# A change to a kernel

A Trainium2 kernel in Tile. Each change is traced through the code before it is run; then its result is given, and at the end why.

## The inputs

From the reference program:

~~~python
D_MODEL = 1024
BATCH = 1
SEQ = 1024
DEPTH = 1
EPS = 1e-6
POOL_WINDOWS = (2, 4, 8, 16)
N_POOL_GROUPS = len(POOL_WINDOWS)
POOL_WIDTH = D_MODEL // 2
POOL_GC = POOL_WIDTH // N_POOL_GROUPS
HEAD_DIM = 64
N_Q_HEADS = (D_MODEL // 2) // HEAD_DIM
N_KV_HEADS = 2
GROUP = N_Q_HEADS // N_KV_HEADS
ATTN_WIDTH = N_Q_HEADS * HEAD_DIM
KV_WIDTH = N_KV_HEADS * HEAD_DIM
WINDOW = 128
BLOCK = 128
NEG_INF = -1e30
ROPE_THETA = 500000.0
ROT_DIM = HEAD_DIM // 4
N_BRANCHES = 2
GATE_WIDTH = N_BRANCHES * D_MODEL
IN_SPLITS = (POOL_WIDTH, POOL_WIDTH + ATTN_WIDTH, POOL_WIDTH + ATTN_WIDTH + KV_WIDTH,
             POOL_WIDTH + ATTN_WIDTH + 2 * KV_WIDTH)
IN_WIDTH = POOL_WIDTH + ATTN_WIDTH + 2 * KV_WIDTH + GATE_WIDTH
D_FF = 4 * D_MODEL
kernel_name = "hybrid_pool_swa_sink_gated_block"
_drawn_inputs = setup_inputs
def setup_inputs(seed: int = 0) -> dict:
    key = jax.random.key(seed)
    ks = jax.random.split(key, 16)
    nrm = jax.random.normal
    f32 = jnp.float32
    def gain(k):
        return 1.0 + 0.1 * nrm(k, (DEPTH, D_MODEL), f32)
    return {
        "x": nrm(ks[0], (BATCH, SEQ, D_MODEL), f32),
        "g_mix_pre": gain(ks[1]),
        "w_in": nrm(ks[2], (DEPTH, D_MODEL, IN_WIDTH), f32) * D_MODEL ** -0.5,
        "b_in": 0.02 * nrm(ks[3], (DEPTH, IN_WIDTH), f32),
        "w_pool": nrm(ks[4], (DEPTH, N_POOL_GROUPS, POOL_GC, POOL_GC), f32) * POOL_GC ** -0.5,
        "pool_scale": 1.0 + 0.1 * nrm(ks[5], (DEPTH, POOL_WIDTH), f32),
        "attn_sinks": 0.5 * nrm(ks[6], (DEPTH, N_Q_HEADS), f32),
        "w_branch_pool": nrm(ks[7], (DEPTH, POOL_WIDTH, D_MODEL), f32) * POOL_WIDTH ** -0.5,
        "w_branch_attn": nrm(ks[8], (DEPTH, ATTN_WIDTH, D_MODEL), f32) * ATTN_WIDTH ** -0.5,
        "w_out": nrm(ks[9], (DEPTH, D_MODEL, D_MODEL), f32) * D_MODEL ** -0.5,
        "g_mix_post": gain(ks[10]),
        "g_mlp_pre": gain(ks[11]),
        "w_up": nrm(ks[12], (DEPTH, D_MODEL, D_FF), f32) * D_MODEL ** -0.5,
        "w_down": nrm(ks[13], (DEPTH, D_FF, D_MODEL), f32) * D_FF ** -0.5,
        "g_mlp_post": gain(ks[14]),
    }
def setup_inputs(seed=0):
    import zlib
    import numpy as np
    out = dict(_drawn_inputs(seed))
    spreads = {}
    factors = {'b_in': 3.3, 'attn_sinks': 8.0}
    for name, (base, spread) in spreads.items():
        noise = np.random.default_rng([zlib.crc32(name.encode()), seed]).standard_normal(out[name].shape)
        drawn = base * np.exp(spread * noise) if base else spread * noise
        out[name] = __import__('jax').numpy.asarray(drawn.astype(out[name].dtype))
    for name, factor in factors.items():
        out[name] = (out[name] * factor).astype(out[name].dtype)
    return out
~~~

## The kernel

This version passes the check below. Parts that the changes do not touch are left out, as marked.

~~~python
import numpy as np
from contextlib import ExitStack
import concourse.bass as bass
import concourse.tile as tile
from concourse import mybir
from concourse._compat import with_exitstack
F32 = mybir.dt.float32
F32R = mybir.dt.float32r
AF = mybir.ActivationFunctionType
ALU = mybir.AluOpType
AX = mybir.AxisListType
P = 128
S = 1024
D = 1024
NT = S // P
NK = D // P
EPS = 1e-6
NEG = -1e30
WINDOWS = (2, 4, 8, 16)
NH = 8
HD = 64
ROT = 16
THETA = 500000.0
F = 4096
NF = F // P
HEAD_ORDER = (0, 4, 1, 5, 2, 6, 3, 7)
PASSES = ((0, 0), (0, 1), (1, 0))
C_ID = 0
C_MASK = C_ID + P
C_COS = C_MASK + 2 * P
C_SIN = C_COS + NT * 8
C_CNT = C_SIN + NT * 8
C_N = C_CNT + 16
V_G = 0
V_BU = V_G + 8
V_BG = V_BU + 4
V_PS = V_BG + 16
V_GM = V_PS + 4
V_N = V_GM + 8
@with_exitstack
def block_kernel(ctx: ExitStack, tc, xt, x, consts, vecs, sinks, b_qkv, g_post, g_mlp_post,
                 w_qkv, w_u, w_g, w_pool, w_bp, w_ba, w_o, w_up, w_dn, x1_dram, spill, y_dram, wbp_dram, f_dram, r_dram, out):
    nc = tc.nc
    act, dve, pool, pe = nc.scalar, nc.vector, nc.gpsimd, nc.tensor
    cp = ctx.enter_context(tc.tile_pool(name="cp", bufs=1))
    bcp = ctx.enter_context(tc.tile_pool(name="bcp", bufs=2))
    st = ctx.enter_context(tc.tile_pool(name="st", bufs=3))
    wp = ctx.enter_context(tc.tile_pool(name="wp", bufs=6))
    sp = ctx.enter_context(tc.tile_pool(name="sp", bufs=3))
    psa_pool = tc.tile_pool(name="psa", bufs=1, space=bass.MemoryType.PSUM)
    psum = {"pool": psa_pool.__enter__(), "bufs": {"sc": 1, "at": 3, "mm": 3}}
    z_dram, u_dram = (spill[i:j] for i, j in ((0, 16), (16, 20)))
    cnt = [0]
    def nm(s):
        cnt[0] += 1
        return f"{s}_{cnt[0]}"
    def stage(shape):
        return st.tile([P] + shape, F32, tag="st", name=nm("st"))
    def wslot(shape):
        return wp.tile([P] + shape, F32R, tag="wh", name=nm("wh"))
    yp_pool = tc.tile_pool(name="yy", bufs=4, side="right")
    yy = yp_pool.__enter__()
    ga_ = ctx.enter_context(tc.tile_pool(name="ga", bufs=6))
    ap_pool = tc.tile_pool(name="ap", bufs=1)
    ap_ = ap_pool.__enter__()
    def at(tag, bufs, shape, dt=F32):
        return ap_.tile([P] + shape, dt, tag=tag, name=nm(tag), bufs=bufs)
    def bank(tag, shape=None):
        return psum["pool"].tile([P] + (shape or [512]), F32, tag=tag, name=nm(tag), bufs=psum["bufs"][tag])
    def small(n=8, tag="sm"):
        return sp.tile([P, n], F32, tag=tag, name=nm(tag))
    def flat(t):
        return t.rearrange("p a b -> p (a b)")
    def f32(ap):
        return ap.bitcast(F32)
    def split(hi, lo, src, eng=dve, first=None):
        if first is None:
            act.copy(hi, src)
        else:
            first.tensor_copy(hi, src)
        eng.tensor_tensor(lo, src, f32(hi), ALU.subtract)
# ... lines 82 to 96 left out
    ROOT_D = D ** -0.5
# ... lines 98 to 114 left out
    cst = cp.tile([P, C_N], F32, name="cst")
    vec = cp.tile([P, V_N], F32, name="vec")
    ssq = cp.tile([P, NT], F32, name="ssq")
    ms1 = cp.tile([P, NT], F32, name="ms1")
    eps_y = cp.tile([P, NT], F32, name="eps_y")
    cp.tile([P, 40], F32, name="room")
    snk = cp.tile([P, NH], F32, name="snk")
    nsnk = cp.tile([P, NH], F32, name="nsnk")
    r1 = cp.tile([P, NT], F32, name="r1")
    eps = cp.tile([P, 1], F32, name="eps")
    dve.memset(eps, EPS)
    pad = sp.tile([P, 32], F32, name="pad", bufs=1)
    dve.memset(pad, NEG)
    ws_first = stage([768])
    nc.scalar.dma_start(ws_first[:, :512], w_qkv[0][:, :512])
    warm = small(1, "warm")
    act.activation(warm, eps, AF.Identity)
    ident = cst[:, C_ID:C_ID + P]
    from_prev = cst[:, C_MASK:C_MASK + P].bitcast(mybir.dt.uint32)
    own_t = cst[:, C_MASK + P:C_MASK + 2 * P]
    neg = pad[:, :1]
    def bcast(src, n):
        t = bcp.tile([P, 1024], F32, tag="bc", name=nm("bc"))
        nc.sync.dma_start(t[:, :n], src.unsqueeze(0).broadcast_to([P, n]))
        return t
    xpool = tc.tile_pool(name="xp", bufs=16, side="right", reuse_waits="tile")
    xp = xpool.__enter__()
    xs_ = []
    wq, wkv = [], []
    zeros = xp.tile([P, 2, 512], F32R, tag="x", name="zeros")
    dve.memset(f32(zeros[:, 0, :]), 0.0)
    def mm_q(n, k, bq):
        for j, (xh, h) in enumerate(PASSES):
            pe.matmul(bq, xs_[k][n // 4][:, xh, n % 4 * P:(n % 4 + 1) * P], wq[k][:, h, :],
                      start=k == 0 and j == 0, stop=k == NK - 1 and j == 2)
    def bkv_of(n):
        return bkv[n // 2 * 2][:, n % 2, :] if n < 4 else bkv[n][:, 0, :]
    def mm_kv(n, k, joint=False):
        for j, (xh, h) in enumerate(PASSES):
            pe.matmul(bkv_of(n), xs_[k][n // 4][:, xh, n % 4 * P:(n % 4 + 1) * P],
                      wkv[k // 2][:, h, k % 2, :], start=k == 0 and j == 0 and not (joint and n % 2),
                      stop=k == NK - 1 and j == 2 and not (joint and n % 2 == 0))
    bq01 = bank("sc", [2, 512])
    bq = {0: bq01[:, 0, :], 1: bq01[:, 1, :], 2: bank("mm"), 3: bank("mm")}
# ... lines 159 to 162 left out
    def token_square(n):
        t = at("s8", 3, [D])
        nc.sync.dma_start(t, x[n])
        act.activation(t, t, AF.Square, accum_out=ssq[:, n:n + 1])
    def cast_x(t, xs, gk, c, o):
        d = slice(c.start - o, c.stop - o)
        act.activation(t[:, 0, d], xs[:, c], AF.Identity, scale=gk)
        dve.scalar_tensor_tensor(t[:, 1, d], xs[:, c], gk, f32(t[:, 0, d]), ALU.mult, ALU.subtract)
    QUARTER, FIRST, SECOND = slice(0, 128), slice(0, 512), slice(512, 1024)
    REST = slice(128, 512)
    owed_x = []
    for k in range(NK):
        xs = at("s4", 4, [S])
        ws = stage([768]) if k else ws_first
        if k == 0:
            nc.sync.dma_start(vec, vecs)
# ... lines 179 to 187 left out
        if k < 2:
            owed_x.append((k, xs))
        elif k == 2:
            for k_, x_ in owed_x:
                nc.sync.dma_start(x_[:, SECOND], xt[k_][:, SECOND])
        halves_ = [xp.tile([P, 2, 512], F32R, tag="x", name=nm("x")) for _ in range(2)]
        gk = vec[:, V_G + k:V_G + k + 1]
        q = wslot([2, 512]) if k < 6 else ga_.tile([P, 2, 512], F32R, tag="ga", name=nm("wq"))
        if k % 2 == 0:
            wkv.append(ga_.tile([P, 2, 2, 256], F32R, tag="ga", name=nm("wkv")))
        kv = wkv[-1]
        xs_.append(halves_)
        if k == 0:
            split(q[:, 0, :], q[:, 1, :], ws[:, :512])
# ... lines 202 to 213 left out
        if k >= 2:
            token_square(k - 2)
        wq.append(q)
        for n in range(4):
            mm_q(n, k, bq[n])
# ... lines 219 to 231 left out
    def pre_qkv(n):
        tf = yy.tile([P, 1024], F32, tag="y", name=nm("y")) if n in (2, 3) else at("qkv", 3, [1024])
# ... lines 234 to 242 left out
        b = sp.tile([P, 10, 2, 8], F32, tag="rb", name=nm("rb"), bufs=1)
# ... lines 244 to 249 left out
    def split_v(src, tag, bufs):
        t = at(tag, bufs, [2, 2, HD], F32R)
        split(t[:, :, 0, :], t[:, :, 1, :], src, pool, pool)
        return t.rearrange("p a l d -> p a (l d)")
# ... lines 254 to 278 left out
    SCALE = HD ** -0.5
    def wide(ap):
        return ap.unsqueeze(1).unsqueeze(1).broadcast_to([P, 2, 2, P])
# ... lines 282 to 299 left out
    def score_prev(n, g):
        s4, other = prev.pop((n, g))
        dve.copy_predicated(s4, wide(from_prev), other)
    def softmax_max(n):
        s8 = scores[n].rearrange("p a b k -> p (a b) k")
        nmx, es, den = (sp.tile([P, NH], F32, tag=t, name=nm(t)) for t in ("nmx", "es", "den"))
        dve.tensor_reduce(nmx, s8, AX.X, ALU.max)
        dve.scalar_tensor_tensor(nmx, nmx, -SCALE, nsnk, ALU.mult, ALU.min)
        dve.tensor_tensor(es, snk, nmx, ALU.add)
        soft[n] = s8, nmx, es, den
    def softmax_exp(n, heads):
        s8, nmx, es, den = soft[n]
        if heads[0] == 0:
            act.activation(es, es, AF.Exp)
        for h in heads:
            act.activation(s8[:, h], s8[:, h], AF.Exp, scale=SCALE, bias=nmx[:, h:h + 1], accum_out=den[:, h:h + 1])
    def softmax_scale(n):
        s8, nmx, es, den = soft.pop(n)
        dve.tensor_tensor(den, den, es, ALU.add)
        dve.reciprocal(den, den)
        dve.tensor_tensor(s8, s8, den.unsqueeze(2).broadcast_to([P, NH, P]), ALU.mult)
    probs = {}
    def attend_t(n):
        s8 = scores.pop(n)
        pt = [at("s4", 4, [NH, P], F32R) for _ in range(2)]
        for kv in range(2):
            b = bank("at", [4, P])
            for m in range(4):
                pe.transpose(b[:, m], s8[:, kv, m], ident)
            split(*(t[:, 4 * kv:4 * kv + 4] for t in pt), b)
        probs[n] = pt, None
    def attend_own(n):
        if n:
            pt = probs[n][0]
            pc = [at("s4", 4, [NH, P], F32R) for _ in range(2)]
            for t, s in zip(pc, pt):
                dve.tensor_tensor(t, f32(s), own_t.unsqueeze(1).broadcast_to([P, NH, P]), ALU.mult)
            probs[n] = pt, pc
    def attend_v(n):
        pt, pc = probs.pop(n)
        yt = yy.tile([P, 2, 4, P], F32, tag="y", name=nm("yt"))
# ... lines 341 to 352 left out
    rb = bcp.tile([P, 1024], F32, tag="bc", name="rb_all")
    def make_rb():
        nc.sync.dma_start(r_dram.rearrange("n p -> p n"), r1)
        nc.sync.dma_start(rb, r_dram.rearrange("n p -> (n p)").unsqueeze(0).broadcast_to([P, S]))
    def load_w(src, shape):
        ws = stage(shape)
        nc.sync.dma_start(ws, src)
        hi, lo = wslot(shape), wslot(shape)
        split(hi, lo, ws)
        return hi, lo
    def mm_fm(bs, whi, wlo, rhs, nk):
        for k in range(nk):
            for th in range(2):
                for hl in range(2):
                    pe.matmul(bs[th], whi[:, k, :], rhs(k, hl, th), start=k == 0 and hl == 0, stop=False)
            for th in range(2):
                pe.matmul(bs[th], wlo[:, k, :], rhs(k, 0, th), start=False, stop=k == nk - 1)
    def xr(k, hl, th):
        return xs_[k][th][:, hl, :]
    OPERAND = {1: "B11", 2: "B21", 3: "B22", 4: "T4", 5: "T1", 6: "T2", 7: "T3"}
    class Pairs:
        def __init__(self, src, big, result, close_first, close0, close1):
            self.src, self.big, self.result = src, big, result
            self.close_first, self.close0, self.close1 = close_first, close0, close1
            self.X = {n: [None] * 4 for n in OPERAND.values()}
            self.raw, self.w, self.sums, self.f0, self.b1 = {}, {}, {}, {}, {}
        def sum_tile(self, p):
            return ga_.tile([P, 2, 4, P], F32, tag="ga", name=nm("ws"))
        def load(self, f, t=None):
            t = stage([NK, P]) if t is None else t
            nc.sync.dma_start(t, self.src[f])
            self.raw[f] = t
        def operand(self, p, i, place=None):
            r0, r1_ = self.raw[2 * p], self.raw.get(2 * p + 1)
            if i in (5, 6, 3):
                if p not in self.sums:
                    self.sums[p] = self.sum_tile(p)
                    dve.tensor_tensor(self.sums[p][:, 0], r1_[:, :4], r1_[:, 4:], ALU.add)
                src, s2 = self.sums[p][:, 0], self.sums[p][:, 1]
                if i == 6:
                    dve.tensor_tensor(s2, src, r0[:, :4], ALU.subtract)
                    src = s2
                elif i == 3:
                    src = r0[:, 4:]
                    dve.tensor_tensor(src, src, s2, ALU.subtract)
            elif i == 7:
                src = r0[:, :4]
                dve.tensor_tensor(src, r0[:, :4], r1_[:, :4], ALU.subtract)
            else:
                src = r0[:, :4] if i == 1 else r0[:, 4:] if i == 2 else r1_[:, 4:]
            if place is None:
                place = self.big if i in (5, 6, 7) and p else wslot
            t = place([2, 4, P])
            split(t[:, 0], t[:, 1], src)
            self.w[p, i] = t
        def prepare(self, p):
            self.load(2 * p)
            self.operand(p, 1)
            self.operand(p, 2)
        def mm(self, b, p, i, kts=range(4), after=False):
            w, xo = self.w[p, i], self.X[OPERAND[i]]
            for kt in kts:
                for j, (wh, xh) in enumerate(PASSES):
                    pe.matmul(b, w[:, wh, kt, :], xo[kt][:, xh, :], start=not after and kt == 0 and j == 0,
                              stop=kt == 3 and j == 2, skip_group_check=after)
        def m1(self, p, b, f=None):
            self.b1[p] = b
            self.mm(b, p, 1)
            self.f0[p] = self.result() if f is None else f
            act.copy(self.f0[p][:, 512:], b)
        def m2(self, p):
            b = self.b1.pop(p)
            self.mm(b, p, 2, after=True)
            self.close_first(self.f0[p][:, :512], b)
        def rest(self, p, f1, b6, b7, b5, done=(), then=None, b4=None):
            f0 = self.f0.pop(p)
            u2 = f0[:, 512:]
            if 6 not in done:
                self.mm(b6, p, 6)
            dve.tensor_tensor(u2, u2, b6, ALU.add)
            if p in self.b1:
                self.f0[p] = f0
                self.m2(p)
            if 7 not in done:
                self.mm(b7, p, 7)
            v7 = f1[:, 512:] if b4 is None else f1[:, :512]
            dve.tensor_tensor(v7, u2, b7, ALU.add)
            if then:
                then()
            self.mm(b5, p, 5)
            dve.tensor_tensor(f1[:, 512:], v7, b5, ALU.add)
            if b4 is None:
                self.mm(b7, p, 4, after=True)
                dve.tensor_tensor(f1[:, :512], u2, b7, ALU.add)
            else:
                self.mm(b4, p, 4)
                dve.tensor_tensor(v7, v7, b4, ALU.add)
            self.close1(2 * p + 1, f1)
            self.mm(b5, p, 3, after=True)
            dve.tensor_tensor(u2, u2, b5, ALU.add)
            self.close0(2 * p, f0)
    wu, wb = {}, {}
    late, todo = [], []
    def flush(todo):
        while todo:
            todo.pop(0)()
    def ar(shape):
        return ga_.tile([P] + shape, F32R, tag="ga", name=nm("ar"))
    def load_wb(gi):
        ws = flat(yy.tile([P, 2, 512], F32, tag="y", name=nm("wb")))
        nc.sync.dma_start(ws, w_bp[gi])
        def part(dj):
            if dj == 0:
                wb[gi] = wslot([D]), wslot([D])
            sl = slice(dj * 512, (dj + 1) * 512)
            hi, lo = (t[:, sl] for t in wb[gi])
            sc = vec[:, V_PS + gi:V_PS + gi + 1]
            act.activation(hi, ws[:, sl], AF.Identity, scale=sc)
            dve.scalar_tensor_tensor(lo, ws[:, sl], sc, f32(hi), ALU.mult, ALU.subtract)
        for dj in range(2):
            todo.append(lambda dj=dj: part(dj))
    def ripe():
        if todo and not held[0]:
            todo.pop(0)()
    def product(p, i):
# ... lines 478 to 486 left out
        if i == 1:
            gt.f0[p] = ga_.tile([P, S], F32, tag="ga", name=nm("f"))
# ... lines 489 to 493 left out
    def wb_half(gi, dj):
        if dj == 0:
            wt[gi] = ga_.tile([P, D], F32, tag="ga", name=nm("wt"))
# ... lines 497 to 506 left out
    wt, wpts, held = {}, [], [False]
    def x_tile(shape):
        return xp.tile([P] + shape, F32R, tag="x", name=nm("ws"))
    def others():
# ... lines 511 to 537 left out
        wpt = bcp.tile([P, 2, 4, P], F32R, tag="bc", name="wpt")
        wpts.append(wpt)
        todo.insert(0, lambda: split(wpt[:, 0], wpt[:, 1], wps))
        def ask(p):
            todo.append(lambda: gt.operand(p, 1, ar if p % 2 else wslot))
            todo.append(lambda: gt.operand(p, 2, x_tile if p < 6 else ar))
        gt.load(4)
        for p in range(8):
# ... lines 546 to 551 left out
            if p < 5:
                gt.load(2 * p + 6)
            if gi not in wb:
                flush(todo)
            yield from wb_half(gi, dj)
            yield from product(p, 2)
    def release():
        held[0] = False
        ripe()
    stream = others()
    owed = [0.0]
    def fill(t):
        owed[0] += t
        while owed[0] > 0:
            c = next(stream, None)
            if c is None:
                owed[0] = 0.0
                return
            owed[0] -= c
# ... lines 571 to 585 left out
    def y_place():
        return flat(yy.tile([P, 2, 512], F32, tag="y", name=nm("t")))
    def gate_close(m, f):
        act.activation(f, f, AF.Sigmoid, bias=vec[:, V_BG + m:V_BG + m + 1])
        nc.scalar.dma_start(z_dram[m], f)
    def gate_close0(m, f):
        gate_close1(m, f)
    def gate_close1(m, f):
        dve.tensor_tensor(f, f, rb, ALU.mult)
        gate_close(m, f)
    def gate_result():
        return flat(yy.tile([P, 2, 512], F32, tag="y", name=nm("z")))
    gt = Pairs([w_g[m] for m in range(16)] + [w_u[m] for m in range(4)], ar, gate_result, None, gate_close0, gate_close1)
    raw_x = {}
    def load_x(kt, place):
        for k in (kt, 4 + kt):
            t = place()
            nc.sync.dma_start(t, xt[k])
            raw_x.setdefault(kt, []).append(t)
    def build_gate(kt, place):
        ab = raw_x.pop(kt)
# ... lines 607 to 622 left out
    def u_sums(p):
        r0, r1_ = gt.raw[2 * p], gt.raw[2 * p + 1]
        t = gt.sums[p] = gt.sum_tile(p)
        dve.tensor_tensor(t[:, 0], r1_[:, :4], r1_[:, 4:], ALU.add)
        dve.tensor_tensor(t[:, 1], t[:, 0], r0[:, :4], ALU.subtract)
        dve.tensor_tensor(r0[:, :4], r0[:, :4], r1_[:, :4], ALU.subtract)
        dve.tensor_tensor(r0[:, 4:], r0[:, 4:], t[:, 1], ALU.subtract)
    def u_split(p, products, place):
        r0, r1_, t = gt.raw[2 * p], gt.raw[2 * p + 1], gt.sums[p]
        src = {6: t[:, 1], 7: r0[:, :4], 5: t[:, 0], 4: r1_[:, 4:], 3: r0[:, 4:]}
        for i in products:
            w = gt.w[p, i] = place([2, 4, P])
            split(w[:, 0], w[:, 1], src[i])
    LOW, HIGH = range(4), range(4, 8)
    with tc.manual_schedule(engines={mybir.EngineType.PE, mybir.EngineType.DVE, mybir.EngineType.Activation}):
# ... lines 638 to 668 left out
        for n in range(NT):
# ... lines 670 to 693 left out
            if n == 5:
                load_x(0, lambda: at("qkv", 3, [S]))
            elif n == 6:
                t0 = build_gate(0, lambda: xp.tile([P, 2, 512], F32R, tag="x", name=nm("T")))
                next(t0)
            elif n == 7:
                next(t0)
                gt.prepare(8)
                gt.load(17)
                load_x(1, y_place)
            held[0] = True
# ... lines 705 to 708 left out
        gt.load(19, ga_.tile([P, NK, P], F32, tag="ga", name=nm("wr")))
        fill(1e3)
        u_sums(8)
        u_split(8, (6, 7, 5), ar)
    ap_pool.__exit__(None, None, None)
    psa_pool.__exit__(None, None, None)
    psum["pool"] = ctx.enter_context(tc.tile_pool(name="ps", bufs=4, space=bass.MemoryType.PSUM,
                                                reuse_waits="tile"))
    psum["bufs"] = {"at": 4, "mm": 4}
    gp_pool = tc.tile_pool(name="gp", bufs=17, reuse_waits="tile")
    gp = gp_pool.__enter__()
    def g32(shape):
        return gp.tile([P] + shape, F32, tag="g", name=nm("g"))
    def gr(shape):
        return gp.tile([P] + shape, F32R, tag="g", name=nm("gr"))
    def u_close(p, f1, b6, b7, b5, b4):
        u2 = gt.f0[p][:, 512:]
        dve.tensor_tensor(u2, u2, b6, ALU.add)
        dve.tensor_tensor(f1[:, :512], u2, b7, ALU.add)
        dve.tensor_tensor(f1[:, 512:], f1[:, :512], b5, ALU.add)
        dve.tensor_tensor(f1[:, :512], f1[:, :512], b4, ALU.add)
        nc.scalar.dma_start(u_dram[2 * p - 15], f1)
    def u_last(p, b5):
        f0 = gt.f0.pop(p)
        dve.tensor_tensor(f0[:, 512:], f0[:, 512:], b5, ALU.add)
        nc.scalar.dma_start(u_dram[2 * p - 16], f0)
    def b32(shape):
        return bcp.tile([P] + shape, F32, tag="bc", name=nm("f"))
    with tc.manual_schedule(engines={mybir.EngineType.PE, mybir.EngineType.DVE, mybir.EngineType.Activation,
                                     mybir.EngineType.SP}):
        gt.m1(8, bank("mm"), b32([S]))
        load_x(2, lambda: g32([S]))
        u_sums(9)
        u_split(8, (4,), wslot)
        gt.m1(9, bank("mm"))
        u_split(9, (6, 7, 5), gr)
        u_split(9, (4,), wslot)
        for p in (8, 9):
            b = gt.b1.pop(p)
            gt.mm(b, p, 2, after=True)
            act.copy(gt.f0[p][:, :512], b)
        ub = {8: [bank("at") for _ in range(4)], 9: [bank("mm") for _ in range(4)]}
        def u_products(kt):
            for p in (8, 9):
                for i, b in zip((6, 7, 5, 4), ub[p]):
                    gt.mm(b, p, i, (kt,))
        u_products(0)
        for kt in (1, 2, 3):
            if kt == 1:
                load_x(3, y_place)
            for _ in build_gate(kt, lambda: gr([2, 512])):
                pass
            if kt == 1:
                for p in (8, 9):
                    u_split(p, (3,), wslot)
            elif kt == 2:
                gt.load(0)
                gt.load(1)
            u_products(kt)
        gt.operand(0, 6)
        uf = [gate_result() for _ in range(2)]
        u_close(8, uf[0], *ub[8])
        gt.f0[0] = gate_result()
        nc.sync.dma_start(gt.f0[0], z_dram[0])
        u_close(9, uf[1], *ub[9])
        gt.mm(ub[8][2], 8, 3, after=True)
        gt.operand(0, 7)
        gt.mm(ub[9][2], 9, 3, after=True)
        u_last(8, ub[8][2])
        gt.load(2)
        gt.load(3, g32([NK, P]))
        u_last(9, ub[9][2])
    asp = [[None, None], [None, None]]
    def load_attn():
        for kh in range(2):
            for th in range(2):
                ws = stage([2, 512])
                nc.sync.dma_start(ws, y_dram[th][:, 2 * kh:2 * kh + 2])
                hi = xp.tile([P, 2, 512], F32R, tag="x", name=nm("yahi"))
                lo = xp.tile([P, 2, 512], F32R, tag="x", name=nm("yalo"))
                split(hi, lo, ws)
                asp[th][kh] = (hi, lo)
    for p in range(8):
        if p + 1 < 8:
            gt.f0[p + 1] = gate_result()
            nc.sync.dma_start(gt.f0[p + 1], z_dram[2 * p + 2])
        if p > 1:
            gt.load(2 * p)
            gt.load(2 * p + 1, g32([NK, P]) if p > 2 else None)
        for i in (6, 7, 5, 4, 3) if p else (5, 4, 3):
            gt.operand(p, i)
        tag = "at" if p % 2 == 0 else "mm"
        gt.rest(p, gate_result(), bank(tag), bank(tag), bank(tag), then=load_attn if p == 7 else None,
                b4=None if p else bank("mm"))
    zg = {}
    def gate_pair(base, j):
        zg[base, j] = [g32([2, 512]) for _ in range(2)]
        for th, t in enumerate(zg[base, j]):
            nc.sync.dma_start(t, z_dram[base + 2 * j:base + 2 * j + 2, :, th * 512:(th + 1) * 512]
                              .rearrange("m p n -> p m n"))
    def branch(w, rhs, base, m):
        if m % 2 == 0:
            gate_pair(base, m // 2)
        z = zg[base, m // 2]
        whi, wlo = load_w(w, [4, P])
        bs = [bank("mm"), bank("mm")]
        mm_fm(bs, whi, wlo, rhs, 4)
        for th in range(2):
            dve.tensor_tensor(z[th][:, m % 2], z[th][:, m % 2], bs[th], ALU.mult)
    def pool_part(gi):
        u = yy.tile([P, S], F32, tag="y", name=nm("d"))
        nc.sync.dma_start(u, u_dram[gi])
        for _ in pool_in(gi, u, y_place):
            pass
        hi = xp.tile([P, S], F32R, tag="x", name=nm("yphi"))
        lo = xp.tile([P, S], F32R, tag="x", name=nm("yplo"))
        split(hi, lo, u)
        ysp[gi] = hi, lo
    gop, wop = {}, {}
    def split_pairs(srcs, place, behind=None):
        ops = [(place([2, 512]), place([2, 512])) for _ in srcs]
        for hi, _ in ops if behind else ():
            pool.tensor_copy(hi[:, 0, :1], behind[:, 0, :1])
        for (hi, lo), t in zip(ops, srcs):
            split(hi, lo, t)
        return ops
    W_Q = {(a, b): w_o[4 * b:4 * b + 4, :, 512 * a:512 * a + 512] for a in range(2) for b in range(2)}
    def wo_load(quad, place, behind=None):
        ts = [place([2, 512]) for _ in range(2)]
        for t in ts if behind else ():
            pool.tensor_copy(t[:, 0, :1], behind[:, 0, :1])
        for j, t in enumerate(ts):
            nc.sync.dma_start(t, W_Q[quad][2 * j:2 * j + 2].rearrange("k p n -> p k n"))
        return ts
    def wo_add(ts, quad):
        for j, t in enumerate(ts):
            pool.dma_start(t, W_Q[quad][2 * j:2 * j + 2].rearrange("k p n -> p k n"), accum_op=ALU.add)
    def a32(shape):
        return ga_.tile([P] + shape, F32, tag="ga", name=nm("s1"))
    def bc32(shape):
        return bcp.tile([P] + shape, F32, tag="bc", name=nm("s3"))
    ysp = {}
    for m in range(8):
        branch(w_ba[m], lambda k, hl, th: asp[th][k // 2][hl][:, k % 2, :], 8, m)
        if m == 4:
            sums = wo_load((1, 0), a32, zg[8, 2][1])
            wo_add(sums, (1, 1))
        if m in (1, 2, 4, 5):
            pool_part({1: 1, 2: 0, 4: 2, 5: 3}[m])
    def merge(j):
        for z, zp in zip(zg[8, j], zg.pop((0, j))):
            dve.tensor_tensor(z, z, zp, ALU.add)
    def merged(kh, th):
        return [zg[8, 2 * kh + j][th] for j in range(2)]
    def x_place(shape):
        return xp.tile([P] + shape, F32R, tag="x", name=nm("wo"))
    b11, b12 = merged(0, 1), merged(0, 0)
    for m in range(8):
        branch(wbp_dram[m], lambda k, hl, th: ysp[k][hl][:, th * 512:(th + 1) * 512], 0, m)
        if m == 4:
            s3 = wo_load((1, 0), bc32, zg[0, 2][1])
            wo_add(s3, (0, 0))
        if m % 2:
            merge(m // 2)
        if m == 0:
            wop[1] = split_pairs(wo_load((0, 0), stage), x_place)
        elif m == 2:
            wop[5] = split_pairs(sums, x_place, zg[0, 1][1])
            wo_add(sums, (0, 0))
        elif m in (4, 6):
            j = m // 2 - 2
            gop.setdefault(1, []).extend(split_pairs(b11[j:j + 1], gr))
            dve.tensor_tensor(b11[j], b11[j], b12[j], ALU.subtract)
    gop[5] = split_pairs(b11, ar)
    xpool.__exit__(None, None, None)
    xqpool = tc.tile_pool(name="xq", bufs=4, side="right", reuse_waits="tile")
    xq = xqpool.__enter__()
    opool = tc.tile_pool(name="wo", bufs=12, side="right", reuse_waits="tile")
    wo = opool.__enter__()
    def o_place(shape):
        return wo.tile([P] + shape, F32R, tag="wo", name=nm("wo"))
    def xq_tile(shape, dt=F32R, name="x1"):
        return xq.tile([P] + shape, dt, tag="x1", name=nm(name))
    def yy_tile(shape, dt=F32R, name="x1"):
        return yy.tile([P] + shape, dt, tag="y", name=nm(name))
    def mean_sq(src_halves, junk_halves):
        a = small(2, "sq")
        for i in range(2):
            act.activation(junk_halves[i], src_halves[i], AF.Square, scale=ROOT_D, accum_out=a[:, i:i + 1])
        b = small()[:, :1]
        dve.tensor_scalar(b, a[:, 0:1], EPS, None, ALU.add)
        r = small(1, "rr")
        rsqrt_sum(r, a[:, 1:2], b)
        return r
    def halves(t):
        return t[:, :512], t[:, 512:]
    hs = [None] * NT
    def wo_mm(i, bs, after=False, blocks=()):
        for t in range(4):
            for kt in range(4):
                for j, (gh, wh) in enumerate(PASSES):
                    pe.matmul(bs[t], gop[i][kt // 2][gh][:, kt % 2, t * P:(t + 1) * P], wop[i][kt // 2][wh][:, kt % 2],
                              start=not after and kt == 0 and j == 0, stop=kt == 3 and j == 2, skip_group_check=after)
                if (t, kt) in blocks:
                    build_first(*blocks[t, kt])
            yield t
    def out_post(n, second):
        t = hs[n]
        src = t[:, :512], second
        xs = stage([D])
        nc.sync.dma_start(xs, x[n])
        r = mean_sq(src, (junk_o, junk_o))
        for dj in range(2):
            sl = slice(dj * 512, (dj + 1) * 512)
            dve.scalar_tensor_tensor(t[:, sl], src[dj], r, gpost_b[:, sl], ALU.mult, ALU.mult)
        dve.tensor_tensor(xs, xs, t, ALU.add)
        nc.sync.dma_start(x1_dram[n], xs)
        act.activation(t, xs, AF.Identity, scale=r1[:, n:n + 1])
    def square_x1(n):
        t = stage([D])
        nc.sync.dma_start(t, x1_dram[n])
        act.activation(t, t, AF.Square, scale=ROOT_D, accum_out=ms1[:, n:n + 1])
    def close_eps():
        dve.tensor_scalar(ms1, ms1, EPS, None, ALU.add)
        dve.tensor_tensor(eps_y, r1, r1, ALU.mult)
        dve.tensor_tensor(eps_y, eps_y, ms1, ALU.mult)
        dve.tensor_tensor(eps_y, eps_y, eps_y, ALU.mult)
        dve.tensor_scalar(eps_y, eps_y, EPS, None, ALU.mult)
    def gain(k):
        return vec[:, V_GM + k:V_GM + k + 1]
    def split_gain(t, src, k):
        act.activation(t[:, 0, :], src, AF.Identity, scale=gain(k))
        dve.scalar_tensor_tensor(t[:, 1, :], src, gain(k), f32(t[:, 0, :]), ALU.mult, ALU.subtract)
    raw = [None] * 4
    def tr_block(th, k, tag="at"):
        b = bank(tag, [4, P])
        for i in range(4):
            pe.transpose(b[:, i, :], hs[4 * th + i][:, k * P:(k + 1) * P], ident)
        return flat(b)
    def build_first(kt, h):
        if h == 0:
            raw[kt] = ga_.tile([P, 2, 512], F32, tag="ga", name=nm("raw"))
        k = 4 * h + kt
        b = tr_block(0, k, "at" if h else "mm")
        t = gr([2, 512])
        split_gain(t, b, k)
        act.activation(raw[kt][:, h, :], b, AF.Identity, scale=gain(k))
        X["B21" if h else "B11"][kt] = t
    def build_second(kt):
        b12, b22 = tr_block(1, kt), tr_block(1, 4 + kt)
        tmp = g32([2, 512])
        r11, r21 = raw[kt][:, 0, :], raw[kt][:, 1, :]
        t3, t2 = tmp[:, 0, :], tmp[:, 1, :]
        act.activation(t3, b12, AF.Identity, scale=gain(kt))
        dve.scalar_tensor_tensor(r11, b12, gain(kt), r11, ALU.mult, ALU.subtract)
        dve.scalar_tensor_tensor(t2, b22, gain(4 + kt), r11, ALU.mult, ALU.subtract)
        dve.scalar_tensor_tensor(t3, b22, gain(4 + kt), t3, ALU.mult, ALU.subtract)
        t = ar([2, 512])
        split_gain(t, b22, 4 + kt)
        X["B22"][kt] = t
        second_parts(kt, (("T2", t2), ("T3", t3)))
        dve.tensor_tensor(r21, r21, t2, ALU.subtract)
    def second_parts(kt, parts):
        for name, src in parts:
            t = (xq_tile([2, 512], name=name) if kt == 0 else
                 fp.tile([P, 2, 512], F32R, tag="T", name=nm(name)))
            split(t[:, 0, :], t[:, 1, :], src)
            X[name][kt] = t
    def build_third(kt):
        second_parts(kt, (("T1", raw[kt][:, 0, :]), ("T4", raw[kt][:, 1, :])))
    def up_close_first(f, b):
        act.activation(f, b, AF.Relu)
    f_odd = {}
    def up_close0(m, f):
        act.activation(f[:, 512:], f[:, 512:], AF.Relu)
        act.activation(f, f, AF.Square)
        def store():
            g = f_odd.pop(m + 1)
            t = g32([2, 512])
            s4 = bcp.tile([P, 1024], F32, tag="bc", name=nm("s4"))[:, :512]
            dve.tensor_tensor(t[:, 0, :], f[:, 512:], g[:, 512:], ALU.add)
            dve.tensor_tensor(t[:, 1, :], t[:, 0, :], f[:, :512], ALU.subtract)
            dve.tensor_tensor(f[:, 512:], f[:, :512], f[:, 512:], ALU.subtract)
            dve.tensor_tensor(s4, g[:, :512], t[:, 1, :], ALU.subtract)
            fd = f_dram[m // 2]
            q = nc.sync if m < NF - 2 else nc.scalar
            q.dma_start(fd[:, 4:6, :], t)
            q.dma_start(fd[:, 0:2, :], f.rearrange("p (a b) -> p a b", b=512))
            q.dma_start(fd[:, 6, :], s4)
        stores.append(store)
    stores = []
    def flush():
        while stores:
            stores.pop()()
    def up_close1(m, f):
        act.activation(f, f, AF.Relu)
        act.activation(f, f, AF.Square)
        f_odd[m] = f
        nc.scalar.dma_start(f_dram[m // 2][:, 2:4, :], f.rearrange("p (a b) -> p a b", b=512))
    def up_big(shape):
        return yy_tile(shape, name="wx")
    class UpPairs(Pairs):
        def sum_tile(self, p):
            return bcp.tile([P, 2, 4, P], F32, tag="bc", name="ws_first") if p == 0 else super().sum_tile(p)
    up = UpPairs(w_up, up_big, lambda: g32([S]), up_close_first, up_close0, up_close1)
    X = up.X
    X4, Y4 = [bank("at") for _ in range(4)], [bank("mm") for _ in range(4)]
    b21, b22 = merged(1, 1), merged(1, 0)
    for n in range(4, NT):
        hs[n] = yy_tile([D], F32)
    for t in wo_mm(1, X4):
        act.copy(hs[4 + t][:, :512], X4[t])
    for p_, q_ in zip(b11, b22):
        dve.scalar_tensor_tensor(p_, p_, -1.0, q_, ALU.mult, ALU.subtract)
    gop[6] = split_pairs(b11, gr)
    wop[6] = split_pairs(sums, wslot)
    wo_add(sums, (0, 1))
# ... lines 1026 to 1029 left out
    for p_, q_ in zip(b12, b22):
        dve.tensor_tensor(p_, q_, p_, ALU.subtract)
    gop[7] = split_pairs(b12, gr)
    wop[7] = split_pairs(s3, o_place)
    gpost_b = bcast(g_post, D)
    act.activation(gpost_b[:, :512], gpost_b[:, :512], AF.Identity, scale=-0.5)
    act.activation(gpost_b[:, 512:], gpost_b[:, 512:], AF.Identity, scale=0.5)
    junk_o = bcp.tile([P, 1024], F32, tag="bc", name="junk_o")[:, :512]
# ... lines 1038 to 1043 left out
    gop[2] = split_pairs(b21, ar)
    wop[2] = split_pairs(wo_load((0, 1), stage), gr)
    for p_, q_ in zip(b11, b21):
        dve.scalar_tensor_tensor(p_, p_, -1.0, q_, ALU.mult, ALU.subtract)
    gop[4] = split_pairs(b11, gr)
    wop[4] = split_pairs(wo_load((1, 1), stage), gr)
    for p in range(3):
        up.prepare(p)
# ... lines 1052 to 1062 left out
    for t in (3,):
        out_post(4 + t, X4[t])
    opool.__exit__(None, None, None)
    fpool = tc.tile_pool(name="fp", bufs=12, side="right", reuse_waits="tile")
    fp = fpool.__enter__()
    NP = NF // 2
    NF0 = 7
    A_OF = {1: 0, 7: 1, 2: 2, 4: 3, 5: 4, 6: 5, 3: 6}
    B_OF = {"B11": (0, 0), "B12": (0, 1), "B21": (1, 0), "B22": (1, 1)}
    NS = NF // 4
# ... lines 1073 to 1075 left out
    def f_block(c, s_):
        return f_rows[s_, c]
    def w_block(name, s_):
        h, dj = B_OF[name]
        return w_rows[s_, h][:, :, dj * 512:(dj + 1) * 512]
    for p in range(3, NF0):
        up.load(2 * p, fp.tile([P, NK, P], F32, tag="T", name=nm("wr")))
    for p in (3, 4):
        for i in (1, 2):
            up.operand(p, i)
    up.load(0)
    up.load(1)
    def first_kt(kt):
        up.mm(b6, 0, 6, (kt,))
        up.mm(b7, 0, 7, (kt,))
# ... lines 1091 to 1121 left out
        up.operand(0, i)
    first_kt(2)
    up.m2(6)
    first_kt(3)
    def load_pair(p):
        up.load(2 * p)
        up.load(2 * p + 1, g32([NK, P]))
    load_pair(1)
    up.rest(0, bcp.tile([P, S], F32, tag="bc", name="f1_first"), b6, b7, bank("at"), done=(6, 7),
            b4=bank("mm"))
    for p in range(1, NP):
        first = p < NF0
        for i in (6, 7, 5, 4, 3) if first else (1, 6, 2, 7, 5, 4, 3):
            up.operand(p, i)
        tag = "at" if p % 2 == 0 else "mm"
        if p == NP - 1:
            for s_, (ft, wt) in ((0, (stage([2, 512]), stage([2, 512]))), (1, (stage([2, 512]), g32([2, 512]))),
                                 (2, (g32([2, 512]), g32([2, 512])))):
                nc.sync.dma_start(ft, f_block(A_OF[1], s_))
                nc.sync.dma_start(wt, w_block("B11", s_))
                early_raw[s_] = ft, wt
            fo = wslot([2, 512]), wslot([2, 512])
            split(*fo, early_raw[0][0])
            wo_ = gr([2, 512]), gr([2, 512])
            split(*wo_, early_raw[0][1])
            opers[1, 0] = fo, wo_
# ... lines 1148 to 1155 left out
        flush()
        up.rest(p, g32([S]), bank(tag), bank(tag), bank(tag))
    flush()
    gfin_b = bcast(g_mlp_post, D)
    act.activation(gfin_b, gfin_b, AF.Identity, scale=-0.5)
    fpool.__exit__(None, None, None)
    gp_pool.__exit__(None, None, None)
    xqpool.__exit__(None, None, None)
    yp_pool.__exit__(None, None, None)
    rpool = tc.tile_pool(name="rp", bufs=24, side="right", reuse_waits="tile")
    rp = rpool.__enter__()
    dl = ctx.enter_context(tc.tile_pool(name="dl", bufs=16, reuse_waits="tile"))
    def acc4(name):
        return [dl.tile([P, 512], F32, tag="acc", name=nm(name), bufs=16) for _ in range(4)]
    def raw_tile():
        return dl.tile([P, 2, 512], F32, tag="raw", name=nm("raw"), bufs=4)
    sq = sp.tile([P, 2, NT], F32, tag="fsq", name="fsq", bufs=1)
    rr = sp.tile([P, NT], F32, tag="frr", name="frr", bufs=1)
    junk = dl.tile([P, 512], F32, tag="junk", name="junk", bufs=1)
    res, xf = {}, {}
    def resident(name, s_):
        t = rp.tile([P, 2, 512], F32, tag="w", name=nm(name))
        nc.sync.dma_start(t, w_block(name, s_))
        res[name, s_] = t
    def streamed(name, s_):
        t = raw_tile()
        nc.sync.dma_start(t, w_block(name, s_))
        return t
    def operands(i, s_):
        if i == 1 and s_ in early_raw:
            ft, wt = early_raw[s_]
        else:
            ft = raw_tile()
            nc.sync.dma_start(ft, f_block(A_OF[i], s_))
            if i == 1:
                resident("B11", s_)
                if s_ - 3 in early_raw:
                    resident("B11", s_ - 3)
                wt = res["B11", s_]
            elif i == 5:
                resident("B12", s_)
                wt = res["B11", s_]
                dve.tensor_tensor(wt, res["B12", s_], wt, ALU.subtract)
            elif i == 2:
                wt = streamed("B21", s_)
            elif i == 3:
                wt = res["B22", s_]
            elif i == 6:
                resident("B22", s_)
                wt = res["B11", s_]
                dve.tensor_tensor(wt, res["B22", s_], wt, ALU.subtract)
            elif i == 7:
                wt = res["B12", s_]
                dve.tensor_tensor(wt, res["B22", s_], wt, ALU.subtract)
            else:
                wt = streamed("B21", s_)
                dve.tensor_tensor(wt, wt, res["B11", s_], ALU.subtract)
        fo = wslot([2, 512]), wslot([2, 512])
        split(*fo, ft)
        wo_ = ar([2, 512]), ar([2, 512])
        split(*wo_, wt)
        opers[i, s_] = fo, wo_
    def down_mm(i, s_, bs, after, order):
        for s2, k2, t in order:
            fo, wo_ = opers[i, s2]
            for j, (fh, wh) in enumerate(PASSES):
                pe.matmul(bs[t], fo[fh][:, k2, t * P:(t + 1) * P], wo_[wh][:, k2, :],
                          start=not after and s2 == 0 and k2 == 0 and j == 0,
                          stop=s2 == NS - 1 and k2 == 1 and j == 2, skip_group_check=after)
    def fin_sq(n, dj, v):
        act.activation(junk, v, AF.Square, scale=ROOT_D, accum_out=sq[:, dj, n:n + 1])
    def fin_gain(dj, o, v):
        dve.tensor_tensor(o, v, gfin_b[:, dj * 512:(dj + 1) * 512], ALU.mult)
    def fin_half(n, dj, v):
        fin_sq(n, dj, v)
        fin_gain(dj, v, v)
    def load_x1(n):
        t = rp.tile([P, 2, 512], F32, tag="w", name=nm("xf"))
        nc.sync.dma_start(flat(t), x1_dram[n])
        xf[n] = t
    def add_eps(ns, dj):
        dve.tensor_tensor(sq[:, dj, ns], sq[:, dj, ns], eps_y[:, ns], ALU.add)
    def fin_out(n, hv):
        for dj in (1, 0):
            o = xf[n][:, dj, :]
            dve.scalar_tensor_tensor(o, hv[dj][n % 4], rr[:, n:n + 1], o, ALU.mult, ALU.add)
            (nc.scalar if dj and n == NT - 1 else nc.sync).dma_start(out[n][:, dj * 512:(dj + 1) * 512], o)
    PRODUCTS = (1, 5, 6, 3, 7, 2, 4)
    LATE = 3
# ... lines 1245 to 1247 left out
    AHEAD = 2
    for j in range(1, AHEAD):
        operands(*steps[j])
    for j, (i, s_) in enumerate(steps):
        if j + AHEAD < len(steps):
            operands(*steps[j + AHEAD])
        if s_ == 0 and i in (1, 5, 2):
# ... lines 1255 to 1293 left out
        if i == 7:
            add_eps(slice(4, NT), 1)
            for n in range(NT):
                load_x1(n)
    rpool.__exit__(None, None, None)
def _layout(inputs):
    a = {k: np.asarray(v) for k, v in inputs.items()}
    f = np.float32
    c = np.ascontiguousarray
    w_in, b_in = a["w_in"][0], a["b_in"][0]
    q = w_in[:, 512:1024].reshape(D, NH, HD)[:, HEAD_ORDER, :].reshape(D, 512)
    bq = b_in[512:1024].reshape(NH, HD)[list(HEAD_ORDER)].reshape(512)
    def fm(w, nm_):
        kk = w.shape[0] // P
        return c(w.reshape(kk, P, nm_, P).transpose(2, 1, 0, 3))
    x = a["x"][0]
    consts = np.zeros((P, C_N), f)
    consts[:, C_ID:C_ID + P] = np.eye(P, dtype=f)
    consts[:, C_MASK:C_MASK + P] = np.triu(np.ones((P, P), f), 1)
    consts[:, C_MASK + P:C_MASK + 2 * P] = np.triu(np.ones((P, P), f))
    inv = f(THETA) ** (-np.arange(0, ROT, 2, dtype=f) / f(ROT))
    ang = np.arange(S, dtype=f)[:, None] * inv[None, :].astype(f)
    for col, t in ((C_COS, np.cos(ang)), (C_SIN, np.sin(ang))):
        consts[:, col:col + NT * 8] = t.reshape(NT, P, 8).transpose(1, 0, 2).reshape(P, NT * 8)
    consts[:, C_CNT:C_CNT + 16] = (f(1.0) / np.arange(1, 17, dtype=f))[None, :]
    vecs = np.concatenate([
        a["g_mix_pre"][0].reshape(8, P).T,
        b_in[:512].reshape(4, P).T,
# ... lines 1322 to 1344 left out
def kernel(**inputs):
# ... lines 1346 to 1349 left out
    for name, arr in _layout(inputs):
        arrays[f"in_{name}_dram"] = np.ascontiguousarray(arr)
        args.append(nc.dram_tensor(f"in_{name}_dram", arr.shape, F32, kind="ExternalInput").ap())
    x1 = nc.dram_tensor("x1_dram", (NT, P, D), F32, kind="Internal").ap()
    spill = nc.dram_tensor("spill_dram", (20, P, S), F32, kind="Internal").ap()
    yd = nc.dram_tensor("y_dram", (2, P, 4, 512), F32, kind="Internal").ap()
    wbp = nc.dram_tensor("wbp_dram", (8, P, 4, P), F32, kind="Internal").ap()
    fd = nc.dram_tensor("f_dram", (NF // 2, P, 7, 512), F32, kind="Internal").ap()
    rd = nc.dram_tensor("r_dram", (NT, P), F32, kind="Internal").ap()
    out = nc.dram_tensor("out_0_dram", (NT, P, D), F32, kind="ExternalOutput").ap()
# ... lines 1360 to 1364 left out
~~~

## The check

Each version is built for the chip and then run in the instruction-level simulator with its race detector on. The run must end, and the outputs must be finite and agree with the reference within bounds. A version can fail by a data race, a semaphore race, a deadlock, NaN or inf, wrong values, a read of memory that it has not written, or a refusal by the build. The simulator fills memory that was never written with NaN and refuses most reads of bytes that still belong to an earlier tile. Tile gives a tile its slot at its first write; tiles of one tag take their slots in the order in which the code first writes them, while other ready work may be reordered; a deadlock over slots is found when the kernel is built.

## Change 1, to the kernel above

~~~diff
--- before.py
+++ after.py
@@ -61,10 +61,18 @@
     yp_pool = tc.tile_pool(name="yy", bufs=4, side="right")
     yy = yp_pool.__enter__()
     ga_ = ctx.enter_context(tc.tile_pool(name="ga", bufs=6))
+    gp_pool = tc.tile_pool(name="gp", bufs=14, reuse_waits="tile")
+    gp = gp_pool.__enter__()
     ap_pool = tc.tile_pool(name="ap", bufs=1)
     ap_ = ap_pool.__enter__()
     def at(tag, bufs, shape, dt=F32):
+        if np.prod(shape) == 1024:
+            return gp.tile([P] + shape, dt, tag="g", name=nm(tag))
         return ap_.tile([P] + shape, dt, tag=tag, name=nm(tag), bufs=bufs)
+    def g32(shape):
+        return gp.tile([P] + shape, F32, tag="g", name=nm("g"))
+    def gr(shape):
+        return gp.tile([P] + shape, F32R, tag="g", name=nm("gr"))
     def bank(tag, shape=None):
         return psum["pool"].tile([P] + (shape or [512]), F32, tag=tag, name=nm(tag), bufs=psum["bufs"][tag])
     def small(n=8, tag="sm"):
@@ -715,12 +723,10 @@
     psum["pool"] = ctx.enter_context(tc.tile_pool(name="ps", bufs=4, space=bass.MemoryType.PSUM,
                                                 reuse_waits="tile"))
     psum["bufs"] = {"at": 4, "mm": 4}
-    gp_pool = tc.tile_pool(name="gp", bufs=17, reuse_waits="tile")
-    gp = gp_pool.__enter__()
-    def g32(shape):
-        return gp.tile([P] + shape, F32, tag="g", name=nm("g"))
-    def gr(shape):
-        return gp.tile([P] + shape, F32R, tag="g", name=nm("gr"))
+    g3_pool = tc.tile_pool(name="g3", bufs=3, reuse_waits="tile")
+    g3_ = g3_pool.__enter__()
+    def g3(shape, dt=F32):
+        return g3_.tile([P] + shape, dt, tag="g3", name=nm("g3"))
     def u_close(p, f1, b6, b7, b5, b4):
         u2 = gt.f0[p][:, 512:]
         dve.tensor_tensor(u2, u2, b6, ALU.add)
@@ -741,7 +747,7 @@
         u_sums(9)
         u_split(8, (4,), wslot)
         gt.m1(9, bank("mm"))
-        u_split(9, (6, 7, 5), gr)
+        u_split(9, (6, 7, 5), lambda shape: g3(shape, F32R))
         u_split(9, (4,), wslot)
         for p in (8, 9):
             b = gt.b1.pop(p)
@@ -776,7 +782,7 @@
         gt.mm(ub[9][2], 9, 3, after=True)
         u_last(8, ub[8][2])
         gt.load(2)
-        gt.load(3, g32([NK, P]))
+        gt.load(3, g3([NK, P]))
         u_last(9, ub[9][2])
     asp = [[None, None], [None, None]]
     def load_attn():
@@ -794,7 +800,7 @@
             nc.sync.dma_start(gt.f0[p + 1], z_dram[2 * p + 2])
         if p > 1:
             gt.load(2 * p)
-            gt.load(2 * p + 1, g32([NK, P]) if p > 2 else None)
+            gt.load(2 * p + 1, g3([NK, P]) if p > 2 else None)
         for i in (6, 7, 5, 4, 3) if p else (5, 4, 3):
             gt.operand(p, i)
         tag = "at" if p % 2 == 0 else "mm"
@@ -802,7 +808,7 @@
                 b4=None if p else bank("mm"))
     zg = {}
     def gate_pair(base, j):
-        zg[base, j] = [g32([2, 512]) for _ in range(2)]
+        zg[base, j] = [(g3 if (base, j) == (0, 3) else g32)([2, 512]) for _ in range(2)]
         for th, t in enumerate(zg[base, j]):
             nc.sync.dma_start(t, z_dram[base + 2 * j:base + 2 * j + 2, :, th * 512:(th + 1) * 512]
                               .rearrange("m p n -> p m n"))
@@ -956,7 +962,7 @@
         X["B21" if h else "B11"][kt] = t
     def build_second(kt):
         b12, b22 = tr_block(1, kt), tr_block(1, 4 + kt)
-        tmp = g32([2, 512])
+        tmp = g3([2, 512])
         r11, r21 = raw[kt][:, 0, :], raw[kt][:, 1, :]
         t3, t2 = tmp[:, 0, :], tmp[:, 1, :]
         act.activation(t3, b12, AF.Identity, scale=gain(kt))
@@ -984,7 +990,7 @@
         act.activation(f, f, AF.Square)
         def store():
             g = f_odd.pop(m + 1)
-            t = g32([2, 512])
+            t = (g3 if m < 14 else g32)([2, 512])
             s4 = bcp.tile([P, 1024], F32, tag="bc", name=nm("s4"))[:, :512]
             dve.tensor_tensor(t[:, 0, :], f[:, 512:], g[:, 512:], ALU.add)
             dve.tensor_tensor(t[:, 1, :], t[:, 0, :], f[:, :512], ALU.subtract)
@@ -1010,7 +1016,11 @@
     class UpPairs(Pairs):
         def sum_tile(self, p):
             return bcp.tile([P, 2, 4, P], F32, tag="bc", name="ws_first") if p == 0 else super().sum_tile(p)
-    up = UpPairs(w_up, up_big, lambda: g32([S]), up_close_first, up_close0, up_close1)
+    made = []
+    def up_result():
+        made.append(0)
+        return (g3 if len(made) == 7 else g32)([S])
+    up = UpPairs(w_up, up_big, up_result, up_close_first, up_close0, up_close1)
     X = up.X
     X4, Y4 = [bank("at") for _ in range(4)], [bank("mm") for _ in range(4)]
     b21, b22 = merged(1, 1), merged(1, 0)
@@ -1125,7 +1135,7 @@
     first_kt(3)
     def load_pair(p):
         up.load(2 * p)
-        up.load(2 * p + 1, g32([NK, P]))
+        up.load(2 * p + 1, g3([NK, P]))
     load_pair(1)
     up.rest(0, bcp.tile([P, S], F32, tag="bc", name="f1_first"), b6, b7, bank("at"), done=(6, 7),
             b4=bank("mm"))
@@ -1135,7 +1145,7 @@
             up.operand(p, i)
         tag = "at" if p % 2 == 0 else "mm"
         if p == NP - 1:
-            for s_, (ft, wt) in ((0, (stage([2, 512]), stage([2, 512]))), (1, (stage([2, 512]), g32([2, 512]))),
+            for s_, (ft, wt) in ((0, (stage([2, 512]), stage([2, 512]))), (1, (stage([2, 512]), g3([2, 512]))),
                                  (2, (g32([2, 512]), g32([2, 512])))):
                 nc.sync.dma_start(ft, f_block(A_OF[1], s_))
                 nc.sync.dma_start(wt, w_block("B11", s_))
@@ -1159,6 +1169,7 @@
     gfin_b = bcast(g_mlp_post, D)
     act.activation(gfin_b, gfin_b, AF.Identity, scale=-0.5)
     fpool.__exit__(None, None, None)
+    g3_pool.__exit__(None, None, None)
     gp_pool.__exit__(None, None, None)
     xqpool.__exit__(None, None, None)
     yp_pool.__exit__(None, None, None)
~~~

### Trace

1. The hunks, in order.
 - `gp` (tag "g", 14 slots of 4 KiB, `reuse_waits="tile"`) opens before `ap`. `at()` sends every 1024-element tile there, and `g32`/`gr` move up.
 - The 17-slot `gp` is replaced by `g3` (tag "g3", 3 slots) in the second phase.
 - `u_split(9, (6, 7, 5))` goes to `g3`.
 - `gt.load(3)` and the odd `gt.load` for p > 2 go to `g3`.
 - `gate_pair(0, 3)` goes to `g3`.
 - `tmp` in `build_second` goes to `g3`.
 - The store's `t` goes to `g3` for m < 14, else `g32`.
 - `up_result`: the seventh result goes to `g3`, the others to `g32`.
 - `load_pair` and the early weight of step 1 go to `g3`.
 - `g3_pool` exits just before `gp_pool`.

2. Sizes and the pool stack. `np.prod(shape) == 1024` admits [S], [D], [1024] and [NH, P], 4096 bytes a partition in F32 or F32R, so no slot is undersized. [2, 2, HD] is 256 and stays in `ap`. Left side: `ga`, `gp`, `ap`; `ap` leaves, `g3` goes on top of `gp`, then `g3` leaves, then `gp`. The exits nest. From the second phase 14 + 3 = 17 slots, as before.

3. First-phase space. The visible 4 KiB tags move from 3 + 4 + 3 = 10 slots in `ap` to 14 in `gp`, a growth of 16 KiB less any further 1024-element tags. In the second phase, xp 64, yy 16, ga 24, wp 24, st 12, bcp 8 and gp 68 KiB make 216 KiB before `cp` and `sp`. That phase passed, so the limit in this build is above the approximately 208 KiB the Trainium skill gives; some setting in the lines left out must account for it. With `gp` at 56 KiB, `ap`'s small tiles have the 12 KiB that `g3` takes later, plus slack. Their tags are in lines left out, so the total cannot be formed; this stays open.

4. First-phase slots. Do merged tags deadlock? The visible separate caps were s8 3, s4 4, qkv 3. In code order those visible tags hold at most 10 live tiles, and 14 cover them. First trip: k = 0 takes one `xs`, and from k = 2 `token_square` adds one. Middle trip: a block holds two `pt`, two `pc`, scores and qkv. Last: `load_x(0)` adds two at n = 5, released by `build_gate(0)`. The new constraint is first-write order across former tags, which is code order, and the engines under `manual_schedule` follow that order. No cycle shows.

5. Second phase, `gp`. `load_x(2, ...)` takes 2. `OPERAND` names four T operands; for kt = 1, 2, 3 `build_gate(..., gr)` makes 12 if all four go through `place` (its body is left out). 2 + 12 = 14, and the old 2 + 3 + 12 = 17 is the old constant. The first-phase occupants have had their readers issued earlier, so the SP loads can complete.

6. Second phase, `g3`. Slots 0, 1, 2 hold w[9,6], w[9,7], w[9,5]. `gt.load(3, g3(...))` needs one back. Could SP block something those readers need? The last readers are in `u_products(3)`, fed by `load_x(3, y_place)`, which SP issued earlier. The load waits only on earlier work. Then raws 7, 9, 11, 13, 15 follow; raw 3 is read at p = 1 and is gone before raw 11 needs its place. `gate_pair(0, 3)` at m = 6 comes after all the gate pairs. Closed.

7. Branches. zg[8, 0..3] hold 8 in `gp`. zg[0,0] and zg[0,1] are released by `merge` at m = 1 and 3. At m = 4: 8 + zg[0,2] 2 + gop[1] 2 = 12; the second half of gop[1] makes 14 at most. zg[0,3] sits in `g3`, so it fits. The `behind` reads name zg[8,2], zg[0,1] and zg[0,2], all written by DMA before and not yet popped.

8. Output products. gop[6] takes 4 after `wo_mm(1)` is issued, so gop[1]'s 4 come free. gop[7] wants 4 more: 8 sources + 4 + 4 = 16 against 14. What frees two? gop[6] goes when product 6 has run, and that needs neither gop[7] nor its slots. Its issue is presumably in lines 1038 to 1043, left out. This part is not under `manual_schedule`, so other ready work can proceed: a wait, not a visible cycle. Later, wop[2], gop[4] and wop[4] total 12 beside the dying b11 and b21, with earlier products draining.

9. Up phase, the tightest count. X["B11"] and X["B21"] hold 8 `gr` tiles. `m1` for pairs 0 to 6 calls `result()` seven times: six `g32` make 8 + 6 = 14, and the seventh, `len(made) == 7`, goes to `g3`. The first `rest` uses `f1_first` in `bcp`. At p = 1 `flush()` comes before `up.rest(p, g32([S]), ...)`: store(0) takes `t` from `g3`, reads f0[0] and frees its slot, and f1 takes it. The count returns to 14.

10. `g3` in that phase. f0[6] keeps one slot until its store at p = 7. Two remain for `tmp`, the odd raws and `t`. With raw 3 and a prefetched raw 5, `t` waits for raw 3, whose readers are the operands of p = 1, made before `flush()`. Those depend on operand slots freed by earlier pairs, not on `t`. `tmp` ends with `dve.tensor_tensor(r21, r21, t2, ...)` and its splits, so two slots rotate through kt = 0..3. From m = 14 `t` is in `gp`, which has emptied of early results by then.

11. Last pair, p = 15. Before `flush()` `gp` holds 8 X, f0[14], f_odd[29], two early `g32` for step 2 and two `gr` in `wo_`: 14. Store(28) then wants `t` from `g32`, and it alone frees f0[14] and f_odd[29]. Is that a deadlock? `m1(15)` must run before `rest` (operand 1 is built with the pair); it calls `self.mm(b, p, 1)` before `result()`. That is the last reader of X["B11"], so four slots come free: f0[15], `t`, f1, and one spare. The matmul needs w[15,1], built before the early block, and a bank, neither dependent on `t`. The exact call is in the lines left out, 1148 to 1155. The early g3 tile is written after raw 29 has died. The suspicion closes.

12. Operand legality and data. Only the placement of SBUF tiles changes; engines, dtypes and access patterns are as before, and each new tile is written by its own DMA, copy or ALU op before any read.

13. Weighing. Every count lands at 14 + 3 with a release that depends only on earlier work. The riskiest new access is `t` of the store for m = 28, closed by `self.mm(b, p, 1)` freeing the four B11 tiles. What remains is hidden first-phase space and build-time deadlock in lines left out. The forecast is a pass, with deadlock as the likeliest fault.

Verdict before the run: it passes the check (chance of passing: 74 in 100).

### Result

The version passed the check.

## Why change 1 passed

A near version deadlocked:

~~~text
DeadlockException: Deadlock detected!
Tile g_887_5145 (needed by I-5147, InstTensorTensor from kernel.py::995) is waiting for a slot of tag 'g' of pool 'gp' (bufs=14); all of that tag's slots are held by g_811_4667, g_817_4700, g_823_4733, g_825_4748, g_833_4814, g_844_4866, gr_774_4520, gr_785_4558, gr_788_4574, gr_791_4591, gr_813_4674, gr_815_4683, gr_819_4707, gr_821_4716.
Tile wh_925_5455 (needed by I-5456, InstTensorCopy from kernel.py::86) is waiting for a slot of tag 'wh' of pool 'wp' (bufs=6); all of that tag's slots are held by wh_883_5134, wh_884_5138, wh_897_5241, wh_898_5245, wh_911_5348, wh_912_5352.
[cut]
~~~

From that version to this one:

~~~diff
--- before.py
+++ after.py
@@ -991,5 +991,5 @@
         def store():
             g = f_odd.pop(m + 1)
-            t = g32([2, 512])
+            t = (g3 if m < 14 else g32)([2, 512])
             s4 = bcp.tile([P, 1024], F32, tag="bc", name=nm("s4"))[:, :512]
             dve.tensor_tensor(t[:, 0, :], f[:, 512:], g[:, 512:], ALU.add)
~~~

The tightest point is the first store in the up phase. X["B11"] and X["B21"] are eight `gr` tiles. `result()` runs for pairs 0 to 6 before the first store. Six of those results are `g32`, and the seventh goes to `g3` through `len(made) == 7`. That is 8 + 6 = 14, every slot of `gp`.

The store writes `t` before its last reads of `f`, so f0[0] cannot leave until `t` has a slot. `t = (g3 if m < 14 else g32)([2, 512])` takes it from the other pool. The store then runs, f0[0] goes, and the f1 of pair 1 has a place.

The near version used `g32([2, 512])`. Its message names g_887, needed by the InstTensorTensor at kernel.py::995, which is the store's first `dve.tensor_tensor(t[:, 0, :], ...)`. The holders are eight `gr` and six `g` tiles, as counted. That this is store(0) is likely; the message does not name m. The `wh` wait is likely downstream.

With m = 2p, the `g3` branch covers pairs 0 to 6; by m = 14 those early results are gone.

The rule comes from the code and the message: a tile must not need a slot when every slot of its tag is released only by instructions that must wait for its own first write.

On a chip. No chip run of this version is shown, and a pass in the simulator leaves that open.

The trace in hindsight. The forecast was right. Step 9 decided it: "six `g32` make 8 + 6 = 14", with store(0) taking `t` from `g3`; the near version's holder list shows the same eight and six.

Step 13 is false in "Every count lands at 14 + 3": step 8 counted 16 against 14. It also ranked the store for m = 28 as riskiest, though the demonstrated break is at the first stores.

Steps 3, 4, 5, 8, 9, 10 and 11 leaned on left-out lines: `ap`'s small tags, `build_gate`, the issue of product 6, and the `load_pair` and `m1` calls. The pass settles the open space doubt of step 3 and the slot doubts of steps 4, 8 and 11 for this build.

To carry over. When a pool is shrunk and its tiles are divided between two tags, count the live tiles at each place where a temporary must be written before the tiles it reads can be released, and check that its own tag has a slot that earlier work frees.
